# A change to a kernel

A Trainium2 kernel in raw Bass. Each change is traced through the code before it is run; then its result is given, and at the end why.

## The inputs

From the reference program:

~~~python
D_MODEL = 1024
BATCH = 1
SEQ = 512
DEPTH = 2
RET_HEADS = 4
RET_DK = 128
RET_DV = 128
FOX_HEADS = 8
FOX_DH = 64
D_FF = 2816
CHUNK = 128
Q_BLOCK = 128
ROPE_BASE = 10000.0
EPS = 1e-6
RET_QK = RET_HEADS * RET_DK
RET_V = RET_HEADS * RET_DV
FOX_W = FOX_HEADS * FOX_DH
IN_SPLITS = (RET_QK, RET_QK, RET_V, RET_V, FOX_W, FOX_W, FOX_W, FOX_HEADS, D_MODEL, D_MODEL)
IN_COLS = sum(IN_SPLITS)
BLOCK = 128
NORM_EPS = 1e-6
SWA_WINDOW = 128
SWA_HEADS = 4
SWA_KV_HEADS = 2
SWA_HEAD_DIM = 64
CONV_WIDTH = 256
CONV_K = 3
MLA_HEADS = 4
MLA_Q_RANK = 256
MLA_KV_RANK = 128
MLA_NOPE_DIM = 64
MLA_ROPE_DIM = 32
MLA_V_DIM = 64
ROPE_THETA = 10000.0
SB_HEADS = 4
SB_HEAD_DIM = 64
GROUP_WIDTH = 256
N_GROUPS = 4
D_MIX = GROUP_WIDTH * N_GROUPS
A_Q = SWA_HEADS * SWA_HEAD_DIM
A_KV = SWA_KV_HEADS * SWA_HEAD_DIM
SB_W = SB_HEADS * SB_HEAD_DIM
D_IN = int(sum(IN_SIZES))
SPLIT_IDX = [int(v) for v in np.cumsum(IN_SIZES)[:-1]]
_drawn_inputs = setup_inputs
def setup_inputs(seed=0):
    out = dict(first_inputs(seed))
    for name, value in second_inputs(seed + 1).items():
        if name != "x":
            out[name + "_2"] = value
    return out
def setup_inputs(seed=0):
    import zlib
    import numpy as np
    out = dict(_drawn_inputs(seed))
    spreads = {}
    factors = {'ret_norm': 3.362,
     'norm_ffn2': 2.733,
     'attn_sinks_2': 8.0,
     'conv_b_2': 8.0,
     'mla_q_norm_2': 5.922,
     'mla_kv_norm_2': 3.596}
    for name, (base, spread) in spreads.items():
        noise = np.random.default_rng([zlib.crc32(name.encode()), seed]).standard_normal(out[name].shape)
        drawn = base * np.exp(spread * noise) if base else spread * noise
        out[name] = __import__('jax').numpy.asarray(drawn.astype(out[name].dtype))
    for name, factor in factors.items():
        out[name] = (out[name] * factor).astype(out[name].dtype)
    return out
~~~

## The kernel

This version passes the check below. Parts that the changes do not touch are left out, as marked.

~~~python
from contextlib import ExitStack
import numpy as np
import concourse.bass as bass
import concourse.mybir as mybir
F32 = mybir.dt.float32
F32R = mybir.dt.float32r
I32 = mybir.dt.int32
BF16 = mybir.dt.bfloat16
ALU = mybir.AluOpType
ACT = mybir.ActivationFunctionType
AX_X = mybir.AxisListType.X
P = 128
D, S, DEPTH, F = 1024, 512, 2, 2816
# ... lines 14 to 75 left out
N_VEC = V_SINK + DEPTH * SWH
# ... lines 77 to 100 left out
        self.sem, self.names, self.n, self.started = sem, names, len(names), started
# ... lines 102 to 105 left out
def build(nc, stream, x_in, vec, const, mask, decay, rope, ff_w, pos, rows, out):
    ctx = ExitStack()
    with ctx:
        def sb(name, shape, dt=F32, stack=ctx):
            return stack.enter_context(nc.sbuf_tensor(name, shape, dt))
        def gap(name, size, stack=ctx):
            sb("gap_" + name, [P, size // 4], F32, stack)
        def sem(name):
            return ctx.enter_context(nc.semaphore(name))
# ... lines 115 to 159 left out
        whole = sb("whole", [P, S], F32, ffn)
        mask32 = sb("mask32", [P, N_MASK], F32, ffn)
# ... lines 162 to 232 left out
        y_mla = sb("y_mla", [P, TT, GROUP], F32, hyb)
        y_sb = sb("y_sb", [P, TT, GROUP], F32, hyb)
        y_conv = sb("y_conv", [P, 2, S], F32, hyb)
        qkv_mem = ExitStack()
        vtm = sb("vtm", [P, TT, TM_COLS], F32, qkv_mem)
        gap("aq", 256, qkv_mem)
        aq = sb("aq", [P, 2, S], F32, qkv_mem)
        ak = sb("ak", [P, S], F32, qkv_mem)
        dq = sb("dq", [P, 2, S], F32, qkv_mem)
        dk = sb("dk", [P, 2, S], F32, qkv_mem)
        stick_mem = ExitStack()
        dqh, dql, dkh, dkl = (sb(name, [P, 2, S], F32R, stick_mem) for name in ("dqh", "dql", "dkh", "dkl"))
        stick_mem.close()
        mq = sb("mq", [P, MH, S], F32, qkv_mem)
        mk = sb("mk", [P, MH, S], F32, qkv_mem)
        vm = sb("vm", [P, TT, MH * M_V], F32, qkv_mem)
        cgs = sb("cgs", [P, S], F32, qkv_mem)
        cxs = diag
        cu = sb("cu", [P, CONV_K - 1 + S], F32, qkv_mem)
        cy = sb("cy", [P, S], F32, qkv_mem)
        lat_mem = ExitStack()
        gap("cqh", 160, lat_mem)
        cqh = sb("cqh", [P, 2, S], F32R, lat_mem)
        cql = sb("cql", [P, 2, S], F32R, lat_mem)
        ckh = sb("ckh", [P, S], F32R, lat_mem)
        ckl = sb("ckl", [P, S], F32R, lat_mem)
        cq = sb("cq", [P, 2, S], F32, lat_mem)
        ckv = sb("ckv", [P, S], F32, lat_mem)
        qsq = sb("qsq", [P, 2, S], F32, lat_mem)
        ksq = sb("ksq", [P, S], F32, lat_mem)
        lstd = sb("lstd", [P, 2, TT], F32, lat_mem)
        linv = sb("linv", [P, 2, TT], F32, lat_mem)
        diag_q = sb("diag_q", [P, S], F32, lat_mem)
        diag_k = sb("diag_k", [P, S], F32, lat_mem)
        cn = sb("cn", [P, 2, S], F32, lat_mem)
        t1 = sb("t1", [P, S], F32, lat_mem)
        t2 = sb("t2", [P, S], F32, lat_mem)
        msw = sb("msw", [P, S], F32, lat_mem)
        lat_mem.close()
        lsg = sb("lsg", [P, 2, 10 * P], F32, qkv_mem)
        prt_mem = ExitStack()
        prt = sb("prt", [P, 2, 10 * P], F32, prt_mem)
        prt_mem.close()
        spl_mem = ExitStack()
        gap("spl", 10 * P * 4, spl_mem)
        spl = sb("spl", [P, 10 * P], F32, spl_mem)
        spl_mem.close()
        sph = sb("sph", [P, 10 * P], F32R, qkv_mem)
        spo = sb("spo", [P, 10 * P], F32R, qkv_mem)
        pr, yv = lsg, ssq
        smx = sb("smx", [P, 2, TT], F32, qkv_mem)
        snm = sb("snm", [P, 2, TT], F32, qkv_mem)
        ssum = sb("ssum", [P, 2, TT], F32, qkv_mem)
        sinv = sb("sinv", [P, 4, TT], F32, qkv_mem)
        esk = sb("esk", [P, 2, TT], F32, qkv_mem)
        gsum = sb("gsum", [P, 4, TT], F32, qkv_mem)
        swa_mem = ExitStack()
        gap("gates", 2 * S * 4, swa_mem)
        aqh, aql = (sb(name, [P, 2, S], F32R, swa_mem) for name in ("aqh", "aql"))
        akh, akl = (sb(name, [P, S], F32R, swa_mem) for name in ("akh", "akl"))
        swa_mem.close()
        gates = sb("gates", [P, KD, S], F32, qkv_mem)
        xt = sb("xt", [P, 2 * TT, S], F32, qkv_mem)
        qkv_mem.close()
        out_mem = ExitStack()
        g_post = sb("g_post", [P, D], F32, out_mem)
        g_next = sb("g_next", [P, D], F32, out_mem)
        hn = sb("hn", [P, 2, D], F32, out_mem)
        yg = sb("yg", [P, 2, S], F32, out_mem)
        gstd = sb("gstd", [P, 4, TT], F32, out_mem)
        ginv = sb("ginv", [P, 4, TT], F32, out_mem)
        zsum = sb("zsum", [P, 2, TT], F32, out_mem)
        zrest, zstd, zinv, xsum, xstd, xinv = (sb(name, [P, TT], F32, out_mem)
                                               for name in ("zrest", "zstd", "zinv", "xsum", "xstd", "xinv"))
        gap("ygh", 352, out_mem)
        ygh = sb("ygh", [P, KD, S], F32R, out_mem)
        ygl = sb("ygl", [P, KD, S], F32R, out_mem)
        out_mem.close()
        hyb.close()
        raw_in = [sem(f"raw_in{i}") for i in range(RAW_SLOTS)]
# ... lines 313 to 318 stand in the diff
        memsets = sem("memsets")
        mask_set = sem("mask_set")
        stored = sem("stored")
        half_tile = sem("half_tile_dve")
        resid = Steps(sem("residual_dve"), "X")
        prep = Steps(sem("prep_dve"), "XH", "XL")
        acc = Steps(sem("squares_dve"), "ACC")
        warm_set = sem("warm_set_dve")
        start_h = sem("start_operand_act")
        prep_sq = Steps(sem("prep_act"), "SQ")
        gains_set = sem("both_gains_dve")
        fin_sq = Steps(sem("final_squares_act"), "SQ")
        fin_acc = Steps(sem("final_squares_dve"), "ACC")
        fin_sd = Steps(sem("final_act"), "S2")
        fin_r = Steps(sem("final_dve"), "R1", "A", "B", "R2")
        fin_x = Steps(sem("final_x_dve"), "X")
        chain_col_pe = Steps(sem("chain_col_pe"), "COL")
        chain_bc_pe = Steps(sem("chain_bc_pe"), "BC")
        chain_sd = Steps(sem("chain_act"), "SD")
        chain = Steps(sem("chain_dve"), "RC", "DG", "RB")
        fin = Steps(sem("ffn_in_dve"), "A", "B", "U", "UL")
        fin_act = Steps(sem("ffn_in_act"), "SILU", "UH")
        fout = Steps(sem("ffn_out_pe"), *range(KD))
        tm = Steps(sem("tm_dve"), *[f"RV{i}" for i in range(TT)], *[f"FV{i}" for i in range(TT)])
        ffs = Steps(sem("forget_dve"), "H", "L", "Z", "ZB", "LF", "C", "CH", "CL0", "CL1")
        ffs_pe = Steps(sem("forget_pe"), "FF")
        ffs_act = Steps(sem("forget_act"), "ABS", "EXP", "LN")
        rg = Steps(sem("rg_dve"), "T", started=1)
        rg_act = Steps(sem("rg_act"), "S", started=1)
        ret_sc, ret_pv, ret_tr = (Steps(sem(f"ret_{k}_pe"), "P") for k in ("scores", "values", "turned"))
        ret = Steps(sem("ret_dve"), "Q", "QC", "QS", "QR", "K", "KC", "KS", "KR", "G0", "P0", "P1", "P2", "P3", "G1")
        ret_end = Steps(ret.sem, "Q", "QC", "QS", "QR", "K", "KC", "KS", "KR", "P0", "P1", "P2", "P3", "G0", "G1")
        ret_n = Steps(sem("ret_norm_dve"), "RC", "N0", "N1", "N2", "N3")
        ret_y = Steps(sem("ret_out_dve"), "Y", "YL")
        ret_sw = Steps(sem("ret_swap_act"), "Q0", "Q1", "K0", "K1")
        ret_sq = Steps(sem("ret_norm_act"), "S0", "S1", "S2", "S3", "SD")
        ret_h = Steps(sem("ret_out_act"), "YH")
        fx_set = sem("fox_set_dve")
        fx_s = [Steps(sem(f"fox_scores_{e}_pe"), "P") for e in "ab"]
        fx_v = Steps(sem("fox_values_pe"), "P")
        fx_t = [Steps(sem(f"fox_turned_{e}_pe"), "T0", "T1", "T2") for e in "ab"]
        fx_q = Steps(sem("fox_qk_dve"), "Q", "K")
        fx_p = Steps(sem("fox_rest_dve"), "QA", "QB", "CA", "CB", "KA", "KB")
        fx_r = Steps(sem("fox_qk_act"), "QA", "QB", "RA", "RB", "KA", "GA", "KB", "GB")
        fx_m = [Steps(sem(f"fox_max_{e}_dve"), "M", "N") for e in "ab"]
        fx_n = [Steps(sem(f"fox_normed_{e}_dve"), "R1", "R0", "N") for e in "ab"]
        fx_o = [Steps(sem(f"fox_turned_{e}_dve"), "E") for e in "ab"]
        fx_l = Steps(sem("fox_out_dve"), "YL")
        fx_x = [Steps(sem(f"fox_exp_{e}_act"), "X1", "X0") for e in "ab"]
        fx_c = [Steps(sem(f"fox_turned_{e}_act"), "E0", "E2") for e in "ab"]
        fx_h = Steps(sem("fox_out_act"), "YH")
        mrg_d = Steps(sem("merge_dve"), "G", "R", "F", "M", "L")
        mrg_a = Steps(sem("merge_act"), "SR", "SF", "MH")
        trig = Steps(sem("trig_dve"), "F", "A", *[f"{w}{i}" for w in "sc" for i in range(7)])
        trig_act = Steps(sem("trig_act"), "SIN0", "SIN1", "COS")
        pj = Steps(sem("proj_dve"), "T0", "T1", "T2", "T3", "Q0", "Q1", "KV", "AK", "A0", "A1", "D0", "D1", "E0", "E1")
        lat_pe = Steps(sem("latent_pe"), "COL", "BC")
        lat = Steps(sem("latent_dve"), "SUM", "I", "GQ", "GK", "N0", "N1", "L0", "NK", "L1", "LK")
        lat_act = Steps(sem("latent_act"), "S0", "S1", "SK", "DQ", "DK", "H0", "H1", "HK")
        mla = Steps(sem("mla_q_dve"), "Z", "KC", "KM", "KR", *[f"{w}{h}" for h in range(MH) for w in "CSR"])
        mla_act = Steps(sem("mla_q_act"), "KV", "KW", *[f"{w}{h}" for h in range(MH) for w in "PVW"])
        key_pe = Steps(sem("mla_turned_pe"), "T")
        nope_pe = Steps(sem("mla_keys_pe"), "N")
        kv = Steps(sem("mla_kv_dve"), "V0", "V1")
        kv_act = Steps(sem("mla_kv_act"), "C1", "C2", "C3", "N0", "N1", "N2", "N3")
        conv = Steps(sem("conv_dve"), "C", "X", "U", "A", "B", "D", "G", "Y")
        mla_sc = Steps(sem("mla_scores_pe"), "SC")
        mla_mx = Steps(sem("mla_max_dve"), "M", "N")
        mla_ex = Steps(sem("mla_exp_act"), "X")
        mla_pe = Steps(sem("mla_turned_probs_pe"), "T0", "T1", "T2")
        mla_v = Steps(sem("mla_values_pe"), "V", "B")
        mla_y = Steps(sem("mla_values_act"), "Y")
        mla_o = Steps(sem("mla_out_dve"), "O0", "O1")
        mla_dve = Steps(sem("mla_values_dve"), "E", "R")
        mla_ev = Steps(sem("mla_turned_probs_act"), "E0", "E2")
        swa_hi = Steps(sem("swa_operands_act"), "K", "Q0", "Q1")
        swa_lo = Steps(sem("swa_operands_dve"), "K", "Q0", "Q1")
        stick_hi = Steps(sem("stick_operands_act"), "Q0", "K0", "Q1", "K1")
        stick_lo = Steps(sem("stick_operands_dve"), "Q0", "K0", "Q1", "K1")
        swa_sc = Steps(sem("swa_scores_pe"), "SC")
        swa_mx = Steps(sem("swa_max_dve"), "M", "S", "N")
        swa_ex = Steps(sem("swa_exp_act"), "X", "K")
        swa_pe = Steps(sem("swa_turned_probs_pe"), "T0", "T1")
        swa_v = Steps(sem("swa_values_pe"), "V", "B")
        swa_y = Steps(sem("swa_values_act"), "Y")
        swa_o = Steps(sem("swa_out_dve"), "O0", "O1")
        swa_dve = Steps(sem("swa_values_dve"), "E", "Q", "R")
        swa_ev = Steps(sem("swa_turned_probs_act"), "E0")
        sb_sc = Steps(sem("stick_scores_pe"), "Z")
        sb_ln = Steps(sem("stick_log_act"), "AB", "EX", "LN")
        sb_keep = Steps(sem("stick_log_dve"), "S0", "S1", "K0", "S2", "K1", "K2")
        sb_hi = Steps(sem("stick_rounded_act"), "H0", "H1", "H2")
        sb_lo = Steps(sem("stick_rest_dve"), "LS0", "L0", "L1", "L2", "LS")
        sb_pe = Steps(sem("stick_values_pe"), "A", "V")
        sb_dve = Steps(sem("stick_values_dve"), "T")
        sb_act = Steps(sem("stick_values_act"), "P", "O")
        gn_pe = Steps(sem("group_pe"), "COL", "T0", "T1", "T2", "BC")
        gn = Steps(sem("group_dve"), "SUM", "I0", "C", "N0", "N1", "I1", "N2", "DG", "B0", "B1")
        gn_act = Steps(sem("group_act"), "S1", "Q0", "Q1", "S0", "D0", "S2", "D1")
        gate_in = Steps(sem("gate_in_dve"), "G")
        gate_s = Steps(sem("gate_silu_act"), "S")
        gate_y = Steps(sem("gated_dve"), "Y")
        gate_h = Steps(sem("gated_hi_act"), "H")
        gate_l = Steps(sem("gated_lo_dve"), "L")
        sqrt_set = sem("sqrt_set_act")
        x_tr = Steps(sem("x_turned_pe"), "T")
        x_tok = Steps(sem("x_turned_act"), "E")
        rows_in = sem("rows_in")
        out_pe = Steps(sem("out_pe"), "T0", "T1", "T2")
        out_sq = Steps(sem("out_squares_act"), "H", "Q0", "Q1", "Q2", "Q3")
        out_sd = Steps(sem("out_std_act"), "SD")
        out_rest = Steps(sem("out_rest_dve"), "B")
        post = Steps(sem("post_dve"), "RC", "Z0", "Z1", "X")
        next_sq = Steps(sem("next_act"), "Q", "SD")
        next_h = Steps(sem("next_dve"), "RC", "H")
        next_tr = Steps(sem("next_turned_pe"), "T")
        next_hi = Steps(sem("next_hi_act"), "A", "B")
        next_lo = Steps(sem("next_lo_dve"), "A", "B")
        HEAD_AT = ((2, 0), (3, 0), (2, 128), (4, 0))
        FOX_AT = ((3, 256), (3, 0), (2, 0), (4, 0))
        HALVES = (slice(0, FDH), slice(FDH, P))
        FOX_KEYS = ((6, (0, 1, 3, 6)), (7, (2, 4, 7, 9)), (5, (5, 8)))
        KEYS_AT = (0, 512, 1024, 896)
        VALUES = (1, 2)
        HEAD_OUT = 2 * P
        KEY_ROWS = slice(64, 64 + KR_W)
        FIRST_BLOCK = (0, 1, 3, 6)
        STICK_AT = (0, 512, 1024, 896)
        SWA_BANKS = (2, 3)
        STICK = ((0, 0), (1, 0), (2, 0), (1, 384))
        STICK_BANKS = ((2, 3, 4), (1, 5, 0))
        PIECES = ((0, 0, 512), (1, 512, 512), (2, 1024, 256))
        FILL_BANK = (0, 1, 0, 1, 0, 1, 0, 1, 7, 7, 7, 7, 7, 6)
        CONV_TILES = 3 * (CONV_W // P)
        GROUP_BANKS = ((4, 5), (0, 1), (2, 3))
        OUT_BANKS = ((4, 5, 6, 7), (0, 1, 2, 3))
        X_TURNED = ((0, 1, 2), (3, 4, 5), (6, None, 7))
        OFF = (0, 512, 896, 1152)
        FIRST_BANKS = ((4, 5), (4, 0))
        def rest_done(d):
            rest = KF - KT_MAJOR
            return range(d * rest // UNITS, (d + 1) * rest // UNITS)
        block = ctx.enter_context(nc.Block())
        @block.sync
        def _(sp):
            sp.dma_start(raw[:, 0, :], stream[0]).then_inc(raw_in[0], 16)
            sp.dma_start(vecs[:], vec).then_inc(vec_in, 16)
            sp.dma_start(raw[:, 1, :], stream[1]).then_inc(raw_in[1], 16)
            for i in range(X_PARTS // 2, X_PARTS):
                d = slice(i * KD // X_PARTS, (i + 1) * KD // X_PARTS)
                sp.dma_start(x[:, d, :], x_in[:, d, :]).then_inc(x_part[i], 16)
            sp.dma_start(cst[:], const).then_inc(const_in, 16)
            sp.dma_start(mask32[:], mask).then_inc(mask_in, 16)
            sp.dma_start(posi[:], pos).then_inc(pos_in, 16)
            with sp.Fori(1, N_PANELS // RAW_SLOTS) as g:
                for n in range(RAW_SLOTS):
                    sp.wait_ge(split_lo, g * RAW_SLOTS + (n + 1 - RAW_SLOTS))
                    sp.dma_start(raw[:, n, :], stream[g * RAW_SLOTS + n]).then_inc(raw_in[n], 16)
            for t in range(TT - 1):
                sp.wait_ge(*post.at((DEPTH - 1) * TT + t, "X"))
                sp.dma_start(out[t], x[:, 2 * t:2 * t + 2, :]).then_inc(stored, 16)
            sp.wait_ge(half_tile, 1)
            sp.dma_start(out[TT - 1, :, 0], x[:, KD - 2, :]).then_inc(stored, 16)
# ... lines 482 to 487 stand in the diff
                s, c = w
                pe.matmul(o, wh[:, s, c], rhs_h, start=first, stop=False)
                pe.matmul(o, wh[:, s, c], rhs_l, start=False, stop=False)
                return pe.matmul(o, wl[:, s, c], rhs_h, start=False, stop=last)
            def unit(u):
                return slice(u * P, (u + 1) * P)
            def panel_ready(at):
                pe.wait_ge(split_lo, at.done())
            def x_ready(n, d):
                pe.wait_ge(*prep.at(n * KD + d, "XL"))
            def col_panel(o, at):
                panel_ready(at)
                for k in range(KD):
                    last = mm3(o, (at.slot, unit(k)), xh[:, k, :], xl[:, k, :], k == 0, k == KD - 1)
                last.then_inc(panel_done, 1)
            def chain_col(n, b):
                pe.wait_ge(*acc.at(n * KD + KD - 1, "ACC"))
                for t in range(TT):
                    last = pe.matmul(bank[b][:, t:t + 1], ssq[:, t * P:(t + 1) * P], ones[:, 0:1],
                                     start=True, stop=True)
                last.then_inc(chain_col_pe.sem, 1)
            def chain_bc(n, b):
                pe.wait_ge(*chain.at(n, "DG"))
                pe.matmul(bank[b][:], ones, diag[:], start=True, stop=True).then_inc(chain_bc_pe.sem, 1)
            def ffn_in(f, n, idx, first_banks):
                late = n == 0
                def pair(j, at, it, first):
                    q = 2 * (j % 2)
                    a, b = (bank[i] for i in (first_banks if first and j == 0 else (q, q + 1)))
                    if first:
                        if j < 2:
                            pe.wait_ge(*resid.at(n * KD + (1 if j == 0 else KD - 1), "X"))
                    else:
                        pe.wait_ge(*fin.at(it - 2, "B"))
                    for half in range(2):
                        panel_ready(at + half)
                        for i in range(KD // 2):
                            k = half * (KD // 2) + i
                            if first and j == 0:
                                x_ready(n, k)
                            for side, o in enumerate((a, b)):
                                last = mm3(o[:], ((at + half).slot, unit(2 * i + side)), xh[:, k, :], xl[:, k, :],
                                           k == 0, k == KD - 1)
                        last.then_inc(panel_done, 1)
                        if first and j == 1:
                            if half == late:
                                chain_bc(n, 7)
                            elif late:
                                pe.wait_ge(const_in, 16)
                                chain_col(n, 6)
                    if first and j == 0 and not late:
                        chain_col(n, 6)
                for j in range(2 + 2 * late):
                    pair(j, idx + 2 * j, f * KF + j, j < 2 + late)
                with pe.Fori(1 + late, KF // 2) as i:
                    for j in range(2):
                        pair(j, (idx + 2 * j).fours(i), f * KF + i * 2 + j, False)
            def ffn_out(f, idx):
                ob = [bank[i] for i in (4, 5, 6, 7, 0, 1, 2, 3)]
                def k_panel(at, it, kt, first):
                    panel_ready(at)
                    pe.wait_ge(*fin.at(it, "UL"))
                    for d in range(KD):
                        if first and d == 4:
                            pe.wait_ge(*fin.at(f * KF + KF - 1, "B"))
                        last = mm3(ob[d][:], (at.slot, unit(d)), uh[:, kt, :], ul[:, kt, :], first, False)
                    last.then_inc(panel_done, 1)
                for kt in range(SLOTS):
                    k_panel(idx + kt, f * KF + kt, kt, kt == 0)
                with pe.Fori(1, KT_MAJOR // SLOTS) as i:
                    for q in range(SLOTS):
                        k_panel((idx + q).fours(i), f * KF + i * SLOTS + q, i * SLOTS + q, False)
                rest = KF - KT_MAJOR
                pe.wait_ge(*fin.at(f * KF + KF - 1, "UL"))
                for u in range(KD * rest):
                    p, d, kt = u // UNITS, u // rest, KT_MAJOR + u % rest
                    if u % UNITS == 0:
                        panel_ready(idx + KT_MAJOR + p)
                    last = mm3(ob[d][:], ((idx + KT_MAJOR + p).slot, unit(u % UNITS)), uh[:, kt, :], ul[:, kt, :],
                               False, kt == KF - 1)
# ... lines 568 to 702 left out
            def merge(l, idx):
# ... lines 704 to 718 left out
                for q in range(2):
                    _, r, f = (bank[b] for b in banks[q])
# ... lines 721 to 1086 left out
            for _ in range(5):
# ... lines 1088 to 1124 left out
        @block.scalar
        def _(act):
# ... lines 1127 to 1598 left out
        @block.vector
        def _(dve):
# ... lines 1601 to 1612 left out
            def add_squares(n, d):
# ... lines 1614 to 1616 left out
                else:
                    dve.wait_ge(*acc.at(n * KD + d - 1, "ACC"))
                    dve.tensor_tensor(ssq[:], ssq[:], (sq, diag)[d % 2][:], ALU.add).then_inc(acc.sem, 1)
# ... lines 1620 to 1658 left out
            def ffn_out(f, n, idx):
# ... lines 1660 to 1664 left out
                for d in range(KD):
# ... lines 1666 to 1671 left out
                    dve.scalar_tensor_tensor(out=x[:, d, :], in0=bank[(4 + d) % 8][:], scalar=0.5,
                                             in1=x[:, d, :], op0=ALU.mult, op1=ALU.add).then_inc(resid.sem, 1)
# ... lines 1674 to 1694 left out
            def retention(l, idx):
                def rotated(it, dst, src, name, at):
# ... lines 1697 to 1702 left out
                    dve.tensor_tensor(dst[:], dst[:], m1[:], ALU.add).then_inc(ret.sem, 1)
# ... lines 1704 to 1829 left out
            def merge(l, idx):
                def tile(d, q, gate_at, out_at):
# ... lines 1832 to 1842 left out
                    dve.tensor_tensor(mg[:], mr[:], mf[:], ALU.add).then_inc(mrg_d.sem, 1)
# ... lines 1844 to 1858 left out
            def reduced(w, dst, shift, ready):
# ... lines 1860 to 1866 left out
                dve.tensor_scalar(k, a, 1 / full, shift, ALU.mult, ALU.add).then_inc(trig.sem, 1)
                dve.wait_ge(*trig.at(0, w + "0"))
                dve.tensor_scalar(k, k, 12582912.0, 12582912.0, ALU.add, ALU.subtract).then_inc(trig.sem, 1)
                dve.wait_ge(*trig.at(0, w + "1"))
                src = a
                for i, c in enumerate((c1, c2, c3)):
                    dve.scalar_tensor_tensor(out=dst, in0=k, scalar=-c, in1=src, op0=ALU.mult, op1=ALU.add)\
# ... lines 1874 to 1876 left out
                dve.tensor_scalar(dst, dst, shift * full, limit, ALU.add, ALU.min).then_inc(trig.sem, 1)
# ... lines 1878 to 1909 left out
            def stick_log_sums(m, h):
# ... lines 1911 to 1916 left out
                def softplus(i):
                    b, c, n = PIECES[i]
                    dve.scalar_tensor_tensor(out=spl[:, c:c + n], in0=bank[banks[b]][:, 0:n], scalar=0.0,
                                             in1=buf[:, c:c + n], op0=ALU.max, op1=ALU.add).then_inc(sb_keep.sem, 1)
# ... lines 1921 to 1943 left out
            def hybrid(m):
# ... lines 1945 to 1972 left out
                def turned_key():
# ... lines 1974 to 1978 left out
                    dve.tensor_tensor(mk[R, 0, :], t1[R, :], t2[R, :], ALU.add).then_inc(mla.sem, 1)
# ... lines 1980 to 1987 left out
                dve.tensor_tensor(qsq[:, 0, :], qsq[:, 0, :], qsq[:, 1, :], ALU.add).then_inc(lat.sem, 1)
# ... lines 1989 to 2027 left out
                for h in range(MH):
# ... lines 2029 to 2033 left out
                    dve.tensor_tensor(mq[R, h, :], t1[R, :], t2[R, :], ALU.add).then_inc(mla.sem, 1)
# ... lines 2035 to 2044 left out
                def conv_step(c):
# ... lines 2046 to 2055 left out
                    elif j == 1:
# ... lines 2057 to 2061 left out
                        dve.tensor_scalar(cy[:], cu[:, 0:S], vecs[:, bass.ds(w, 1)],
                                          vecs[:, bass.ds(m * 2 + V_CB + i, 1)], ALU.mult, ALU.add)\
                           .then_inc(conv.sem, 1)
                        for k, name in ((1, "A"), (2, "B")):
                            dve.wait_ge(*conv.at(it, name))
                            dve.scalar_tensor_tensor(out=cy[:], in0=cu[:, k:k + S], scalar=vecs[:, bass.ds(w + k, 1)],
                                                     in1=cy[:], op0=ALU.mult, op1=ALU.add).then_inc(conv.sem, 1)
# ... lines 2069 to 2113 left out
                for h in range(SWH):
# ... lines 2115 to 2125 left out
                    dve.tensor_tensor(ssum[:, h % 2, :], ssum[:, h % 2, :], esk[:, h % 2, :], ALU.add)\
# ... lines 2127 to 2137 left out
                    if h == SWH - 1:
                        dve.wait_ge(*gn_act.at(m, "Q1"))
                        dve.tensor_tensor(cgs[:], cgs[:], cxs[:], ALU.add).then_inc(gn.sem, 1)
# ... lines 2141 to 2145 left out
                for h in range(BH):
                    dve.wait_ge(*sb_pe.at(m * BH + h, "A"))
                    dve.wait_ge(*sb_lo.at(m * BH + h, "LS"))
                    for b, c, n_ in PIECES:
                        last = dve.tensor_tensor(lsg[:, h % 2, c:c + n_], lsg[:, h % 2, c:c + n_],
                                                 bank[STICK_BANKS[h % 2][b]][:, 0:n_], ALU.add)
# ... lines 2152 to 2210 left out
                dve.tensor_scalar(zrest[:], zsum[:, 0, :], 1.0 / D, EPS, ALU.mult, ALU.add).then_inc(out_rest.sem, 1)
                dve.wait_ge(rows_in, (3 if m else 2) * 16)
                def residual(t):
# ... lines 2214 to 2219 left out
                    for c in range(2):
# ... lines 2221 to 2223 left out
                        if it == DEPTH * TT - 1:
                            dve.wait_ge(*post.at(it, f"Z{c}"))
                            dve.tensor_tensor(x[:, 2 * t + c, :], x[:, 2 * t + c, :], hn[:, t % 2, c * S:(c + 1) * S],
                                              ALU.add).then_inc((half_tile, post.sem)[c], 1)
# ... lines 2228 to 2231 left out
                    dve.tensor_tensor(x[:, tile, :], (x if m else xt)[:, tile, :],
                                      hn[:, t % 2, :].rearrange("p (a s) -> p a s", s=S), ALU.add)\
# ... lines 2234 to 2296 left out
            for l in range(DEPTH):
# ... lines 2298 to 2300 left out
                if l == 0:
                    dve.wait_ge(mask_in, 16)
                    dve.tensor_copy(masks[:], mask32[:]).then_inc(mask_set, 1)
# ... lines 2304 to 2325 left out
                dve.tensor_scalar(fz[0:FF_W], fz[0:FF_W], vecs[0:FF_W, bass.ds(l + V_BF, 1)], None, ALU.add)\
                   .then_inc(ffs.sem, 1)
                for h in range(RH):
# ... lines 2329 to 2332 left out
                    if h == 0:
# ... lines 2334 to 2337 left out
                        dve.tensor_tensor_scan(cum[0:FF_W, :], ones[0:FF_W, 0:1].to_broadcast([FF_W, S]), fz[0:FF_W], 0.0,
                                               ALU.mult, ALU.add).then_inc(ffs.sem, 1)
# ... lines 2340 to 2355 left out
                for d in range(KD):
                    dve.wait_ge(panel_done, (p0 + AT_WOUT + d).done())
                    dve.tensor_tensor(x[:, d, :], bank[2 + 3 * (d % 2)][:], x[:, d, :], ALU.add).then_inc(resid.sem, 1)
# ... lines 2359 to 2368 left out
            for d in range(1, KD):
# ... lines 2370 to 2372 left out
                dve.tensor_tensor(x2[:, 0, :], x2[:, 0, :], x2[:, d, :], ALU.add).then_inc(fin_acc.sem, 1)
# ... lines 2374 to 2439 left out
    whole = w_out[:KT_MAJOR * P].reshape(KT_MAJOR, P, PANEL)
# ... lines 2441 to 2479 left out
def kernel(**inputs):
# ... lines 2481 to 2487 left out
    vec = np.zeros((P, N_VEC), np.float32)
    norms = [a[k][l] for l in range(DEPTH) for k in ("norm_ffn1", "norm_mix", "norm_ffn2")]
    norms += [a["norm_final"], a["norm_pre_2"][0], a["norm_pre_2"][1]]
    for i, g in enumerate(norms):
        vec[:, i * KD:(i + 1) * KD] = columns(g)
    vec[:, V_RET:V_RET + DEPTH * RH] = columns(a["ret_norm"])
    vec[:, V_GRP:V_GRP + DEPTH * KD] = columns(a["group_norm_2"])
    vec[:, V_QN:V_QN + DEPTH * 2] = columns(a["mla_q_norm_2"])
    vec[:, V_KVN:V_KVN + DEPTH] = columns(a["mla_kv_norm_2"])
    vec[:, V_CW:V_CW + DEPTH * 6] = a["conv_w_2"].reshape(DEPTH, CONV_K, 2, P).transpose(3, 0, 2, 1).reshape(P, -1)
    vec[:, V_CB:V_CB + DEPTH * 2] = columns(a["conv_b_2"])
    vec[:, V_SINK:V_SINK + DEPTH * SWH] = a["attn_sinks_2"].reshape(1, -1)
    for r in GATE_ROWS:
        vec[r:r + FH, V_BF:V_BF + DEPTH] = a["b_forget"].T
# ... lines 2502 to 2507 left out
    arrays = {
        "stream": stream,
        "x_t": np.ascontiguousarray(a["x"][0].T.reshape(KD, P, S).transpose(1, 0, 2)),
        "vec": vec, "const": table_of_constants(), "mask": table_of_masks(),
# ... lines 2512 to 2522 left out
~~~

## The check

Each version is built for the chip and then run in the instruction-level simulator with its race detector on. The run must end, and the outputs must be finite and agree with the reference within bounds. A version can fail by a data race, a semaphore race, a deadlock, NaN or inf, wrong values, a read of memory that it has not written, or a refusal by the build. The simulator fills memory that was never written with NaN and refuses most reads of bytes that still belong to an earlier tile.

## Change 1, to the kernel above

~~~diff
--- before.py
+++ after.py
@@ -313,6 +313,7 @@
         split_hi, split_lo = sem("split_hi_act"), sem("split_lo_dve")
         panel_done = sem("panel_done")
         x_part = [sem(f"x_part{i}") for i in range(X_PARTS)]
+        acc_in = sem("acc_in")
         vec_in, const_in, pos_in = sem("vec_in"), sem("const_in"), sem("pos_in")
         mask_in = sem("mask_in")
         tab_in = sem("tab_in")
@@ -482,6 +483,12 @@
             sp.wait_ge(*post.at(DEPTH * TT - 1, "X"))
             sp.dma_start(out[TT - 1, :, 1], x[:, KD - 1, :]).then_inc(stored, 16)
             sp.wait_ge(stored, 16 * (TT + 1))
+        @block.gpsimd
+        def _(gp):
+            gp.dma_start(mask32[:, 0:64], vec[:, 0:64]).then_inc(acc_in, 16)
+            gp.wait_ge(acc_in, 16)
+            gp.dma_start(mask32[:, 0:64], vec[:, 0:64], accum_op=ALU.add).then_inc(acc_in, 16)
+            gp.wait_ge(acc_in, 32)
         @block.tensor
         def _(pe):
             def mm3(o, w, rhs_h, rhs_l, first, last):
~~~

### Trace

1. The diff, hunk by hunk.
 - Hunk 1 adds one semaphore, `acc_in = sem("acc_in")`. No buffer changes.
 - Hunk 2 adds a `@block.gpsimd` body: a plain DMA from `vec[:, 0:64]` (DRAM) to `mask32[:, 0:64]` (SBUF), a wait for 16, a DMA of the same operands with `accum_op=ALU.add`, and a wait for 32.

2. Semaphore `acc_in`. The first DMA takes it from 0 to 16, `gp.wait_ge(acc_in, 16)` follows, the second takes it to 32, and `gp.wait_ge(acc_in, 32)` follows. Only one DMA is in flight per wait, so no wait can be met by a mixture of increments. The name appears nowhere else in the printed lines. The core has 256 semaphores, of which some are reserved. The printed declarations, with the list-valued ones counted twice, come to roughly 170 to 190; the exact total cannot be formed because lines are left out.

3. Legality of the operands. `vec` holds `[P, N_VEC]` float32, as `vec = np.zeros((P, N_VEC), np.float32)` shows, and `mask32` is F32, so there is no cast. Is column 64 within both? `norms` holds 3·2 + 3 = 9 entries of KD = 8 columns, which is 72 columns before V_RET at the earliest, so `vec[:, 0:64]` is in bounds. `mask32` is `[P, N_MASK]`; N_MASK is left out, but the masks serve 128-wide blocks, so at least 64 columns is likely. The Trainium skill's DMA page ties per-element accumulation to the GpSimd queue (SWDGE), and this DMA is issued there. The operation is an add in fp32. Nothing here is refused by a stated rule.

4. Ordering of the two new DMAs. The same page warns that an accumulating DMA beside another access of the same bytes needs the earlier one's semaphore. The wait for 16 supplies the full count between them, so this pair closes.

5. Who else touches `mask32[:, 0:64]`? The sync queue runs `sp.dma_start(mask32[:], mask).then_inc(mask_in, 16)`. It writes all N_MASK columns on all 128 partitions, including the 64 columns the new block writes. What orders it against the gpsimd block? Before that line, the sync stream issues `raw[:, 0, :]`, `vecs`, `raw[:, 1, :]`, x parts and `cst`, with no `wait_ge` printed among them. The gpsimd stream opens with its DMA and waits only on `acc_in`. Neither `mask_in` nor any other semaphore joins the two. So the write of `mask` and the two writes of `vec` are unordered, writer against writer.

6. The reader. The vector engine does `dve.wait_ge(mask_in, 16)` then `dve.tensor_copy(masks[:], mask32[:]).then_inc(mask_set, 1)`. That wait covers the sync DMA only. The gpsimd writes into `mask32[:, 0:64]` are not covered by `mask_in`, so this read is also unordered with both of them. Timing may place the gpsimd writes well before the read, since `l == 0` stands after the first `ffn_in`, but no semaphore states it.

7. Could the values escape? If the mask DMA lands last, the masks are right; if the accumulate lands last, columns 0 to 63 hold twice the norm gains, and the attention masks are wrong. The race detector works on ordering, so it need not depend on which lands last. The masks' use lies in lines left out.

8. Does `mask32` alias other memory? It is allocated from the `ffn` stack, together with `whole`. Buffers allocated after that stack closes, such as the hybrid ones, may reuse its bytes. The gpsimd writes carry no order against those later users either, though the first conflict is already the one in step 5. Is there another gpsimd body that the new one could disturb? The only printed blocks are sync, tensor, scalar and vector; a second one is not seen.

9. Deadlock: the gpsimd waits are met by its own DMAs, and no other engine waits on `acc_in`. Nothing can hang. NaN: `vec` is an external input with finite values, and the first DMA writes the bytes before the accumulate reads them, so no unwritten byte is read.

10. Weighing. Semaphore arithmetic, legality and bounds close on the printed lines. The overlap of the gpsimd writes with the sync write of `mask32`, and with the vector read that waits only on `mask_in`, has no ordering on any schedule. Wrong values are only possible and depend on timing, while the unordered accesses are certain. The forecast is a data race on `mask32[:, 0:64]`.

Verdict before the run: it fails with a data race (chance of passing: 4 in 100).

### Result

The version failed with a data race.

~~~text
RaceCondition: Single-core race (core 0)
WRITE(mask32) without proper synchronization with prior op WRITE(mask32) that updates acc_in to 16, but this WRITE only waited on acc_in >= 0. Both are SDMA packets (numbered per (queue, engine) ring, over the whole run, in the order their producers registered them): prior is packets on SWDGE queue 0 (qPoolDynamic) engines 0,1,2,3,4,5,6,7,8,9,10,11,12,13,14,15 (#0 on engine 0); current is packets on HWDGE queue of SP (qSPDynamicHW) engines 0,1,2,3,4,5,6,7,8,9,10,11,12,13,14,15 (#6 on engine 0): different DMA queues, and nothing but a waited semaphore orders packets across queues. Remedy: wait  [cut]
Prior Instruction I-98 :  PL DMACopy out=[dt.float32@mask32_set:[[768, 128], [1, 64]]] in=[dt.float32@vec_set:[[136, 128], [1, 64]]] queue=qPoolDynamic mode=Copy oob_is_err=True cce_op=AluOpType.bypass single_packet=False ant_dge_precooked=False  update:S[acc_in]+=16
Current Instruction I-58 :  SP DMACopy out=[dt.float32@mask32_set:[[768, 128], [1, 768]]] in=[dt.float32@mask_set:[[768, 128], [1, 768]]] queue=qSPDynamicHW mode=Copy oob_is_err=True cce_op=AluOpType.bypass single_packet=False ant_dge_precooked=True  update:S[mask_in]+=16
~~~

## Trying a fix

Step 5 found it: the prior write is I-98, the gpsimd plain copy raising `acc_in` to 16; the current one is I-58, the SP load of `mask32`, with `acc_in >= 0`. The remedy text is cut. SP needs a wait for 32, covering the accumulate too, before its load.

~~~diff
--- before.py
+++ after.py
@@ -470,4 +470,5 @@
                 sp.dma_start(x[:, d, :], x_in[:, d, :]).then_inc(x_part[i], 16)
             sp.dma_start(cst[:], const).then_inc(const_in, 16)
+            sp.wait_ge(acc_in, 32)
             sp.dma_start(mask32[:], mask).then_inc(mask_in, 16)
             sp.dma_start(posi[:], pos).then_inc(pos_in, 16)
~~~

Both gpsimd writes land before the SP load overwrites all of `mask32`, so the masks are right, and the vector copy follows both through `mask_in`. The gpsimd block waits only on its own DMAs, so SP cannot deadlock. No count of an old semaphore changes. The remaining risk is a refusal or fault of the accumulating DMA that the race hid, or another fault in left-out lines; both look small. Chance of passing: 93 in 100.

The patched version passed the check.

The run confirms that the wait for 32 closes the race and that the accumulating DMA builds and runs; the patched version was not run on a chip. The patch cures the fault and keeps both Pool writes, though the load overwrites their result before the vector copy reads it. It gives up the overlap of those writes with the mask load and with the `posi` and panel loads that SP issues after it.

## Why change 1 failed

The deciding rule is that only a waited semaphore orders DMAs on different queues; the Trainium skill's DMA page says so too. Before the change the SP load was the only printed writer of `mask32`, and `mask_in` was enough for its reader.

On a chip the order would be left to timing. If the accumulate landed last, columns 0 to 63 of `mask32` would hold twice the values from `vec`, or those values added to the masks (not run). The DMA page also warns that a plain write landing between an accumulate's read and its write is lost. The hazard is therefore not merely the checker's.

The trace in hindsight. Steps 5 and 6 hold, though the message names only the two writes. Step 7 is false where it says "if the accumulate lands last, columns 0 to 63 hold twice the norm gains": an accumulate that reads after the mask load has followed the first Pool write leaves mask plus gains. Twice the gains comes only if the mask write lands before the first Pool write or falls between the accumulate's read and its write. Step 3's guess that N_MASK is at least 64 is settled by the 768 in the message, and `vec` is 136 wide. Step 2's "roughly 170 to 190" is too high: the printed declarations come to 135, `acc_in` included, besides the lists `raw_in` and `x_part`. Step 8 rested on left-out lines.

To carry over. When a DMA on another queue is added to a buffer, list every existing writer of those bytes, and every reader too if the new DMA writes them, and find a waited semaphore, or a chain of waits, that joins each to it; a wait on the engine that issues the new DMA orders only what comes after it there, and what in turn waits for that.
